# A change to a kernel

A Trainium2 kernel in Tile for eight cores. Each change is traced through the code before it is run; then its result is given, and at the end why.

## The inputs

From the reference program:

~~~python
D_MODEL = 1024
BATCH = 1
SEQ = 512
DEPTH = 2
N_MEM = 256
HEAD_DIM = 64
ROPE_DIM = HEAD_DIM // 4
ROPE_THETA = 500000.0
RMS_EPS = 1e-6
N_TOK_HEADS = 12
N_MEM_HEADS = 4
MIX_WIDTH = (N_TOK_HEADS + N_MEM_HEADS) * HEAD_DIM
MEM_Q = N_MEM_HEADS * HEAD_DIM
D_FF = ((8 * D_MODEL // 3 + 255) // 256) * 256
Q_BLOCK = 128
DSA_KV_RANK = 128
DSA_NOPE = HEAD_DIM - ROPE_DIM
IDX_HEADS = 8
IDX_DIM = 64
DSA_TOPK_MAX = 256
DSA_COLS = [N_TOK_HEADS * HEAD_DIM, DSA_KV_RANK, ROPE_DIM,
            IDX_HEADS * IDX_DIM, IDX_DIM, IDX_HEADS, MEM_Q]
NSA_GROUPS = 2
NSA_HPG = N_TOK_HEADS // NSA_GROUPS
CMP_LEN = 32
CMP_STRIDE = 16
CMP_HIDDEN = 128
SLC_LEN = 64
SLC_TOP_MAX = 16
WIN = 512
NSA_Q_BLOCK = 64
FORCE_SCORE = 1e9
NSA_KV = NSA_GROUPS * HEAD_DIM
NSA_COLS = [N_TOK_HEADS * HEAD_DIM, NSA_KV, NSA_KV, NSA_KV, NSA_KV, NSA_KV, NSA_KV,
            N_TOK_HEADS * 3, MEM_Q]
N_A = (DEPTH + 1) // 2
N_B = DEPTH // 2
kernel_name = "hybrid_dsa_nsa_memory_trunk"
def setup_float32(seed: int = 0) -> dict:
    key = jax.random.key(0)
    ks = jax.random.split(key, 24)
    def w(k, shape, fan_in):
        return jax.random.normal(k, shape, jnp.float32) * fan_in ** -0.5
    def gain(k, shape):
        return 1.0 + 0.02 * jax.random.normal(k, shape, jnp.float32)
    return {
        "x": jax.random.normal(ks[0], (BATCH, SEQ, D_MODEL), jnp.float32),
        "mem": jax.random.normal(ks[1], (BATCH, N_MEM, D_MODEL), jnp.float32),
        "attn_norm": gain(ks[2], (DEPTH, D_MODEL)),
        "mem_norm": gain(ks[3], (DEPTH, D_MODEL)),
        "ffn_norm": gain(ks[4], (DEPTH, D_MODEL)),
        "final_norm": gain(ks[5], (D_MODEL,)),
        "dsa_w_in": w(ks[6], (N_A, D_MODEL, sum(DSA_COLS)), D_MODEL),
        "dsa_ckv_norm": gain(ks[7], (N_A, DSA_KV_RANK)),
        "dsa_w_uk": w(ks[8], (N_A, DSA_KV_RANK, DSA_NOPE), DSA_KV_RANK),
        "dsa_w_uv": w(ks[9], (N_A, DSA_KV_RANK, HEAD_DIM), DSA_KV_RANK),
        "nsa_w_in": w(ks[10], (N_B, D_MODEL, sum(NSA_COLS)), D_MODEL),
        "nsa_cmp_pos_k": 0.1 * jax.random.normal(ks[11], (N_B, CMP_LEN, HEAD_DIM), jnp.float32),
        "nsa_cmp_pos_v": 0.1 * jax.random.normal(ks[12], (N_B, CMP_LEN, HEAD_DIM), jnp.float32),
        "nsa_cmp_k_w1": w(ks[13], (N_B, CMP_LEN * HEAD_DIM, CMP_HIDDEN), CMP_LEN * HEAD_DIM),
        "nsa_cmp_k_w2": w(ks[14], (N_B, CMP_HIDDEN, HEAD_DIM), CMP_HIDDEN),
        "nsa_cmp_v_w1": w(ks[15], (N_B, CMP_LEN * HEAD_DIM, CMP_HIDDEN), CMP_LEN * HEAD_DIM),
        "nsa_cmp_v_w2": w(ks[16], (N_B, CMP_HIDDEN, HEAD_DIM), CMP_HIDDEN),
        "mem_w_kv": w(ks[17], (DEPTH, D_MODEL, 2 * MEM_Q), D_MODEL),
        "w_o": w(ks[18], (DEPTH, MIX_WIDTH, D_MODEL), MIX_WIDTH),
        "ffn_w_in": w(ks[19], (DEPTH, D_MODEL, 2 * D_FF), D_MODEL),
        "ffn_w_down": w(ks[20], (DEPTH, D_FF, D_MODEL), D_FF),
    }
def setup_float32(seed=0):
    import zlib
    import numpy as np
    out = dict(_drawn_inputs(seed))
    spreads = {}
    factors = {'attn_norm': 2.761,
     'mem_norm': 8.0,
     'ffn_norm': 2.759,
     'final_norm': 7.303,
     'dsa_ckv_norm': 8.0,
     'nsa_cmp_pos_k': 8.0,
     'nsa_cmp_pos_v': 8.0}
    for name, (base, spread) in spreads.items():
        noise = np.random.default_rng([zlib.crc32(name.encode()), seed]).standard_normal(out[name].shape)
        drawn = base * np.exp(spread * noise) if base else spread * noise
        out[name] = __import__('jax').numpy.asarray(drawn.astype(out[name].dtype))
    for name, factor in factors.items():
        out[name] = (out[name] * factor).astype(out[name].dtype)
    return out
def setup_inputs():
    return {k: jnp.asarray(v).astype(jnp.bfloat16) for k, v in setup_float32(0).items()}
~~~

## The kernel

This version passes the check below. Parts that the changes do not touch are left out, as marked.

~~~python
import math
import numpy as np
import ml_dtypes
from concourse import mybir
import concourse.bass as bass
from concourse.kernels.custom_comms.mesh import tile_mesh_allgather_device, tile_mesh_alltoall_device
F32 = mybir.dt.float32
BF = mybir.dt.bfloat16
H16 = mybir.dt.float16
ACT = mybir.ActivationFunctionType
ALU = mybir.AluOpType
AX = mybir.AxisListType
# ... lines 13 to 29 left out
        for half in range(2):
# ... lines 31 to 50 left out
def kernel(tc, ins, outs):
    nc = tc.nc
    V, S, P, T, Y = nc.vector, nc.scalar, nc.gpsimd, nc.tensor, nc.sync
# ... lines 54 to 57 left out
    d_tabT = nc.inline_tensor(n_tabT, name="tabT")
    d_rot = nc.inline_tensor(n_rot, name="rot")
    d_idf = nc.inline_tensor(eye, name="idf")
    rows = np.arange(768)
# ... lines 62 to 67 left out
    with tc.sbuf_pool(name="sb", bufs=1) as sb, tc.sbuf_pool(name="rot", bufs=2) as rot, tc.sbuf_pool(name="rot3", bufs=3) as rot3, \
# ... lines 69 to 72 left out
        def po(shape, dt=F32):
            return ps1.tile(shape, dt, name="o", tag="o")
        def px(shape, dt=F32):
            return ps1.tile(shape, dt, name="x", tag="x")
        def pt(shape, dt=F32):
            return ptile("t", shape, dt)
        def pS():
            return ptile("S", [128, 2, 512], F32)
        def sbt(name, shape, dt=F32, tag=None):
            return sb.tile(shape, dt, name=name, tag=tag or name)
        warm = sbt("warm", [1, 2])
        V.memset(warm[:], 0.0)
        S.activation(out=warm[:], in_=warm[:], func=ACT.Exp)
# ... lines 86 to 92 left out
        S.dma_start(out=idf[:], in_=d_idf[:])
        load_x(Y, 0)
        S.dma_start(out=gall[0:16, :], in_=ins["attn_norm"].rearrange("a (k p) -> (a k) p", p=128))
# ... lines 96 to 101 left out
        S.dma_start(out=tab2[:], in_=d_tab[bass.ds(pid, 1)].rearrange("o u c -> (o u) c"))
# ... lines 103 to 124 left out
        tabT = sbt("tabT", [128, 2, 64])
# ... lines 126 to 129 left out
        V.tensor_copy(out=idb[:], in_=idf[:])
        idh = sbt("idh", [128, 128], H16)
        V.tensor_copy(out=idh[:], in_=idf[:])
# ... lines 133 to 139 left out
        V.tensor_tensor(out=istk[:], in0=idf[:, 0:64], in1=idf[:, 64:128], op=ALU.add)
        i2 = sbt("i2", [64, 128], H16)
        for half in range(2):
# ... lines 143 to 163 left out
        V.tensor_copy(out=gT[:, 0:16], in_=gps[:])
# ... lines 165 to 167 left out
        V.tensor_tensor(out=xgf[:], in0=xps[:], in1=gbc(0, 64), op=ALU.mult)
        xhl = sbt("xhl", [128, 8, 128], BF)
        S.copy(out=xhl[:, :, 0:64], in_=xgf[:])
        V.tensor_tensor(out=xhl[:, :, 64:128], in0=xgf[:], in1=xhl[:, :, 0:64], op=ALU.subtract)
        ss0 = sbt("ss0", [64, 1])
        junk = sbt("junk", [128, 1024], BF)
        S.activation(out=junk[0:64, :], in_=xt[:], func=ACT.Square, accum_out=ss0[:])
        V.tensor_scalar(out=ss0[:], in0=ss0[:], scalar1=1.0 / 1024, scalar2=EPS, op0=ALU.mult, op1=ALU.add)
# ... lines 176 to 178 left out
        V.tensor_scalar(out=rs8[:], in0=rs0[0:64, :], scalar1=0.125, scalar2=None, op0=ALU.mult)
        xT = sbt("xT0", [128, 8, 64], F32, "xr0")
        S.copy(out=xT[:], in_=xps[:])
        x16 = sbt("x16", [128, 8, 64], H16)
        V.tensor_copy(out=x16[:], in_=xgf[:])
# ... lines 184 to 194 left out
        V.tensor_scalar(out=c1[:], in0=c1[:], scalar1=rs0[:], scalar2=None, op0=ALU.mult)
# ... lines 196 to 198 left out
        S.copy(out=ks[:, 0], in_=kin_)
        V.tensor_tensor(out=ks[:, 1], in0=kin_, in1=ks[:, 0], op=ALU.subtract)
# ... lines 201 to 204 left out
        V.tensor_copy(out=kiT[:], in_=kps[:].rearrange("p a t -> p (a t)"))
# ... lines 206 to 209 left out
        S.copy(out=gT[:, 16:56], in_=gps2[:, 16:56])
# ... lines 211 to 231 left out
        V.tensor_scalar(out=sg[:], in0=c1[:, 208:216], scalar1=0.0, scalar2=2.0, op0=ALU.is_ge, op1=ALU.mult)
        V.tensor_scalar(out=sg[:], in0=sg[:], scalar1=-1.0, scalar2=None, op0=ALU.add)
        wabs = sbt("wabs", [64, 8])
        V.scalar_tensor_tensor(out=wabs[:], in0=c1[:, 208:216], scalar=8 ** -0.5 * 64 ** -0.5, in1=sg[:], op0=ALU.mult, op1=ALU.mult)
        V.tensor_scalar(out=wabs[:], in0=wabs[:], scalar1=rs0[:], scalar2=None, op0=ALU.mult)
# ... lines 237 to 242 left out
        V.tensor_tensor(out=qi[:], in0=qi[:], in1=wabs[:].unsqueeze(2).to_broadcast([64, 8, 64]), op=ALU.mult)
        qs = sbt("qs", [64, 8, 2, 64], H16)
        S.copy(out=qs[:, :, 0, :], in_=qi[:])
        V.tensor_tensor(out=qs[:, :, 1, :], in0=qi[:], in1=qs[:, :, 0, :], op=ALU.subtract)
# ... lines 247 to 250 left out
        S.copy(out=qiT[:], in_=qps[:].rearrange("p h d -> p (h d)"))
# ... lines 252 to 254 left out
        for half in range(2):
# ... lines 256 to 258 left out
        V.tensor_tensor(out=Wd[:], in0=istk[:].unsqueeze(1).to_broadcast([128, 4, 64]), in1=wsel[:].unsqueeze(2).to_broadcast([128, 4, 64]), op=ALU.mult)
        ss2 = sbt("ss2", [64, 1])
        S.activation(out=junk[0:64, 0:128], in_=c1[:, 0:128], func=ACT.Square, accum_out=ss2[:])
        rs2 = sbt("rs2", [64, 1])
        V.tensor_scalar(out=rs2[:], in0=ss2[:], scalar1=1.0 / 128, scalar2=EPS, op0=ALU.mult, op1=ALU.add)
        rsqrt(rs2[:], rs2[:], 1)
        ckn = sbt("ckn", [64, 128], H16)
        V.scalar_tensor_tensor(out=ckn[:], in0=c1[:, 0:128], scalar=rs2[:], in1=gck[:], op0=ALU.mult, op1=ALU.mult)
# ... lines 267 to 269 left out
        S.copy(out=ckT[:], in_=cps[:])
# ... lines 271 to 273 left out
        V.tensor_copy(out=kv16[:, 16:128], in_=kvp[:])
# ... lines 275 to 278 left out
        S.copy(out=pay[:], in_=kvt[:])
# ... lines 280 to 285 left out
        S.copy(out=kvm[:], in_=mq[:])
        kvmA = sbt("kvmA", [128, 8, 256], H16)
        tile_mesh_allgather_device(tc, kvmA[:], kvm[:], "R p f -> S p R f", replica_groups=GROUPS)
        cb = sbt("cb", [64, 512])
        V.tensor_scalar(out=cb[:], in0=posr2[0:64, 0:512], scalar1=tab[:, 32:33], scalar2=NEG, op0=ALU.is_gt, op1=ALU.mult)
        cb2 = sbt("cb2", [128, 256])
        V.tensor_scalar(out=cb2[:], in0=posr2[:, 0:256], scalar1=tab2[:, 33:34], scalar2=NEG, op0=ALU.is_gt, op1=ALU.mult)
# ... lines 293 to 300 left out
            r = rot3.tile([128, 2, 512], H16, name="R%d" % hp, tag="npT" if hp % 2 else "npp")
# ... lines 302 to 305 left out
        for half in range(2):
# ... lines 307 to 311 left out
        for half in range(2):
# ... lines 313 to 319 left out
        S.copy(out=sp1[:], in_=sps[:])
# ... lines 321 to 335 left out
        S.activation(out=q16[:, 0:512], in_=p3[0:64, 0, :], func=ACT.Identity, scale=rs8[:])
        S.activation(out=q16[:, 512:1024], in_=p3[0:64, 1, :], func=ACT.Identity, scale=rs8[:])
# ... lines 338 to 343 left out
        S.copy(out=qT[:], in_=qtp[:].rearrange("d h t -> d t h"))
# ... lines 345 to 353 left out
        def f_scores(tile):
            tile["sp"] = pS()
            tile["scores"](tile["sp"])
        def f_reduce(tile):
            subs, n, nr, sp = tile["subs"], len(tile["subs"]), tile["rows"], tile["sp"]
            mn = rot3.tile([128, 2, 2], F32, name="amn")
            nk = subs[0][1]
            V.tensor_reduce(out=mn[0:nr, :, 0:n], in_=sp[0:nr, :, 0:n * nk].rearrange("p s (m k) -> p s m k", m=n), axis=AX.X, op=ALU.max, negate=True)
            tile["mn"] = mn
        def f_exp(tile):
            nr, sp, mn = tile["rows"], tile["sp"], tile["mn"]
            pp = rot3.tile([128, 2, 512], H16, name="npp", tag="npp")
            ls = rot3.tile([128, 2, 2], F32, name="als")
            for s in range(2):
                for m, (off, nk) in enumerate(tile["subs"]):
                    S.activation(out=pp[0:nr, s, off:off + nk], in_=sp[0:nr, s, off:off + nk], func=ACT.Exp, bias=mn[0:nr, s, m:m + 1], accum_out=ls[0:nr, s, m:m + 1])
            tile["pp"], tile["ls"] = pp, ls
        def f_diag(tile):
            n, nr, ls = len(tile["subs"]), tile["rows"], tile["ls"]
            rl = rot3.tile([128, 2, 2], F32, name="arl")
            V.reciprocal(out=rl[0:nr, :, 0:n], in_=ls[0:nr, :, 0:n])
            D = rot3.tile([128, 2, 2, 128], H16, name="nD", tag="nD")
            gate = tile.get("gate")
            for s in range(2):
                for m in range(n):
                    if gate is not None:
                        V.tensor_scalar(out=D[0:nr, s, m, 0:nr], in0=idh[0:nr, 0:nr], scalar1=rl[0:nr, s, m:m + 1], scalar2=gate[:, s, m:m + 1], op0=ALU.mult, op1=ALU.mult)
                    elif s or tile.get("shadow"):
                        S.activation(out=D[0:nr, s, m, 0:nr], in_=idh[0:nr, 0:nr], func=ACT.Copy, scale=rl[0:nr, s, m:m + 1])
                    else:
                        V.tensor_scalar(out=D[0:nr, s, m, 0:nr], in0=idh[0:nr, 0:nr], scalar1=rl[0:nr, s, m:m + 1], scalar2=None, op0=ALU.mult)
            tile["D"] = D
        def f_T(tile):
            pp, D, nr = tile["pp"], tile["D"], tile["rows"]
            tile["tp"] = []
            for s in range(2):
                tp = pt([128, 4, 128])
                nb = 0
                for m, (off, nk) in enumerate(tile["subs"]):
                    for b in range(nk // 128):
                        T.matmul(tp[:, nb, 0:nr], lhsT=pp[0:nr, s, off + 128 * b:off + 128 * b + 128], rhs=D[0:nr, s, m, 0:nr], start=True, stop=True)
                        nb += 1
                tile["tp"].append((tp, nb))
        def f_copy(tile):
            nr = tile["rows"]
            pT = rot3.tile([128, 2, 4, 128], H16, name="npT", tag="npT")
            for s, (tp, nb) in enumerate(tile["tp"]):
                (S.copy if s or tile.get("shadow") else V.tensor_copy)(out=pT[:, s, 0:nb, 0:nr], in_=tp[:, 0:nb, 0:nr])
            tile["pT"] = pT
        def f_pv(tile):
            tile["pv"](tile["pT"])
        def stage_a(tile):
            f_scores(tile)
            f_reduce(tile)
            f_exp(tile)
            f_diag(tile)
        def stage_b(tile):
            f_T(tile)
            f_copy(tile)
            f_pv(tile)
# ... lines 414 to 418 left out
                if "before" in tile:
                    tile["before"]()
# ... lines 421 to 425 left out
        def mem_tile(l, qmv, oT, vm):
            b0 = 64 * l
            if l:
                qm = qmv
            else:
                mt = pt([128, 4, 64], H16)
                for h in range(4):
                    T.transpose(mt[b0:b0 + 64, h, :], qmv[:, 64 * h:64 * h + 64], idh[0:64, 0:64])
                qm = sbt("qm%d" % l, [128, 4, 64], H16)
                S.copy(out=qm[b0:b0 + 64], in_=mt[b0:b0 + 64])
            def scores(sp):
                for h in range(4):
                    c = 64 * (h % 2)
                    T.matmul(sp[c:c + 64, h // 2, 0:256], lhsT=qm[b0:b0 + 64, h, :], rhs=kvmA[b0:b0 + 64, h, :], start=True, stop=True)
            def pv(pT):
                op = pt([128, 2, 128])
                for pr in range(2):
                    for c in range(2):
                        T.matmul(op[:, pr, :], lhsT=vm[:, c, 2 * pr:2 * pr + 2, :].rearrange("p a d -> p (a d)"), rhs=pT[:, pr, c, :], start=c == 0, stop=c == 1)
                for half in range(2):
                    b = 64 * half
                    S.copy(out=oT[b:b + 64, 6:8, :], in_=op[b:b + 64, :, b:b + 64])
            return {"subs": ((0, 256),), "same": 2, "rows": 128, "scores": scores, "pv": pv}
        oT0 = sbt("oT0", [128, 8, 64], H16)
        vm0 = mem_values(0)
        mt0 = mem_tile(0, q16[:, 768:1024], oT0, vm0)
        vm1 = mem_values(1)
        def gate(dst, src):
            P.tensor_copy(out=dst, in_=src)
# ... lines 455 to 457 left out
        def load_wo(l, after):
            w = sbt("wo%d" % l, [128, 8, 1024], BF, "wo")
            gate(w[0:1, 0, 0:1], after)
            Y.dma_start(out=w[:], in_=ins["w_o"][l].rearrange("(k p) c -> p k c", p=128))
            wo.append(w)
        def load_ffn(l, after):
            g = sbt("wg%d" % l, [128, 2, 8, 352], BF, "wg")
            d = sbt("wd%d" % l, [128, 3, 1024], BF, "wd")
            for gu in range(2):
                gate(g[0:1, gu, 0, 0:1], after)
            gate(d[0:1, 0, 0:1], after)
            gate(d[0:1, 2, 0:1], after)
# ... lines 470 to 475 left out
            wg.append(g)
            wd.append(d)
        load_wo(0, kvAll[0:1, 0, 0:1])
        load_ffn(0, kvmA[0:1, 0, 0:1])
        wn = sbt("wn", [128, 8, 1828], BF, "win")
# ... lines 481 to 484 left out
        gate(wn[0:1, 0, 768:769], kvmA[0:1, 0, 0:1])
        Y.dma_start(out=wn[:, :, 768:1572], in_=wv[:, :, 768:1572])
        for kv, nm in enumerate(("k", "v")):
            Y.dma_start(out=w2[:, kv, :], in_=ins["nsa_cmp_%s_w2" % nm][0])
            Y.dma_start(out=pe[:, kv, :], in_=ins["nsa_cmp_pos_%s" % nm][0])
        def load_w1(after):
            for kv in range(2):
                gate(w1[0:1, kv, 0, 0:1], after)
            for kv, nm in enumerate(("k", "v")):
                Y.dma_start(out=w1[:, kv], in_=ins["nsa_cmp_%s_w1" % nm][0].rearrange("(q p) h -> p q h", p=128))
        def load_wn(after):
            for c in (0, 1572):
                gate(wn[0:1, 0, c:c + 1], after)
            Y.dma_start(out=wn[:, :, 0:768], in_=wv[:, :, 0:768])
            Y.dma_start(out=wn[:, :, 1572:1828], in_=wv[:, :, 1572:1828])
        HS = (slice(0, 32), slice(32, 64))
        def rstd(sq, n, nm, pp=px):
            sp = pp([64, 1])
            for k in range(8):
                T.matmul(sp[0:n, :], lhsT=sq[:, k, :], rhs=onesb[:], start=k == 0, stop=k == 7)
            rs = sbt(nm + "rs", [64, 1])
            V.tensor_scalar(out=rs[0:n, :], in0=sp[0:n, :], scalar1=1.0 / 1024, scalar2=EPS, op0=ALU.mult, op1=ALU.add)
# ... lines 507 to 510 left out
        def warmup(src, rhs, n):
            wp = pt([64, 512])
            m = src.shape[-1]
            for _ in range(n):
                T.matmul(wp[0:m, 0:rhs.shape[-1]], lhsT=src, rhs=rhs, start=True, stop=True)
        def mix(l, h, oT, xin, defer=False, before=None):
            pp = px([128, 8, 32])
            for m in range(8):
                for kk in range(8):
                    T.matmul(pp[:, m, :], lhsT=wo[l][:, kk, 128 * m:128 * m + 128], rhs=oT[:, kk, HS[h]], start=kk == 0, stop=kk == 7)
# ... lines 521 to 524 left out
            V.tensor_tensor(out=xa[:], in0=xin, in1=pp[:], op=ALU.add)
# ... lines 526 to 532 left out
            def scales():
                pq = pt if defer else px
# ... lines 535 to 539 left out
                if h:
                    r128 = sbt("r128%d" % l, [128, 32], F32, "r128")
                    S.copy(out=r128[:], in_=rs[:])
# ... lines 543 to 547 left out
                else:
                    hN = sbt("f%d1h" % l, [128, 320], BF, "fh1")
                    S.copy(out=hN[:, 256:288], in_=rs[:])
# ... lines 551 to 554 left out
            elif defer:
                late0.append(scales)
# ... lines 557 to 563 left out
        def ffn_send(l, h, hA):
            a = sbt("a%d%d" % (l, h), [128, 3, 256], BF, "ffa%d" % h)
            for c in range(3):
                n = 128 if c < 2 else 96
                gp = pS()
                for gu in range(2):
                    for k in range(8):
                        mm_ = T.matmul(gp[0:n, gu, 0:256], lhsT=wg[l][:, gu, k, 128 * c:128 * c + n], rhs=hA[:, :, k, :], start=k == 0, stop=k == 7)
# ... lines 572 to 576 left out
                V.tensor_tensor(out=gr[0:n], in0=gp[0:n, 0, 0:256].rearrange("p (r t) -> p r t", t=32), in1=rb, op=ALU.mult)
# ... lines 578 to 580 left out
                V.tensor_tensor(out=ur[0:n], in0=gp[0:n, 1, 0:256].rearrange("p (r t) -> p r t", t=32), in1=rb, op=ALU.mult)
# ... lines 582 to 584 left out
            for mm in range(4):
                dp = (px if mm % 2 else po)([128, 2, 256])
# ... lines 587 to 591 left out
                src = dp[:].rearrange("p q (s u) -> p s q u", u=32)
                (S.copy if mm % 2 else V.tensor_copy)(out=part[:, :, 2 * mm:2 * mm + 2, :], in_=src)
# ... lines 594 to 596 left out
        def ffn_recv(l, h, xa, part, rcv):
            if h and not l:
                warmup(part[:, 0, 0, :], wd[l][:, 0, 0:512], 12)
            yp = pt([128, 8, 32])
# ... lines 601 to 608 left out
        vp = pt([128, 4, 64], H16)
        for i in range(4):
            T.transpose(vp[:, i], vN[64:128, i].rearrange("d r p -> d (r p)"), idh[64:128, 64:128])
        S.copy(out=Vd[:], in_=vp[:].unsqueeze(2).to_broadcast([128, 4, 2, 64]))
# ... lines 613 to 615 left out
        V.tensor_scalar(out=mc0[:], in0=posr2[0:64, 0:128], scalar1=tab[:, 32:33], scalar2=NEG, op0=ALU.is_gt, op1=ALU.mult)
        st = [None, None]
        def dsa_tile(iis):
            subs = []
            off = 0
            for i in iis:
                subs.append((off, 128 * i + 128))
                off += 128 * i + 128
            def scores(sp):
                for s in range(2):
                    for i, (o, nk) in zip(iis, subs):
                        cols = slice(192 * i + 96 * s, 192 * i + 96 * s + 96)
                        T.matmul(sp[0:96, s, o:o + nk], lhsT=qTf[:, cols], rhs=kn[:, 0:i + 1], start=True, stop=False)
                        T.matmul(sp[0:96, s, o:o + nk], lhsT=edt[:, cols], rhs=Mb[:, 0:nk] if i else mc0[:], start=False, stop=True)
            def pv(pT):
                if iis[0] % 2 == 0:
                    OO.append(po([128, 2, 2, 96]))
                for s in range(2):
                    n = 0
                    for i in iis:
                        for b in range(i + 1):
                            T.matmul(OO[i // 2][:, i % 2, s, :], lhsT=Vd[:, b].rearrange("p a d -> p (a d)"), rhs=pT[:, s, n, 0:96], start=b == 0, stop=b == i)
                            n += 1
            return {"subs": tuple(subs), "same": iis[0] + 1 if len(iis) == 1 else 0, "rows": 96, "scores": scores, "pv": pv}
        def dsa_half(h):
            Of = OO[h][:].rearrange("p a s n -> p (a s n)")
            for par in range(2):
                b = 64 * par
                src = Of[b:b + 64, :].rearrange("d (t hp q) -> d hp t q", hp=6, q=2)[:, :, :, par]
                (S.copy if par else V.tensor_copy)(out=oT0[b:b + 64, 0:6, HS[h]], in_=src)
            st[h] = mix(0, h, oT0, xT[:, :, HS[h]])
# ... lines 647 to 649 left out
        mvp = pt([64, 128])
        T.matmul(mvp[:], lhsT=idf[64:128, 64:128], rhs=m8[64:128, :], start=True, stop=True)
        mg = sbt("mg", [64, 128])
        V.tensor_tensor(out=mg[:], in0=mvp[:], in1=m8[0:64, ::-1], op=ALU.max)
        thr = sbt("thr", [64, 1])
        V.tensor_reduce(out=thr[:], in_=mg[:], axis=AX.X, op=ALU.min)
        V.tensor_scalar(out=thr[:], in0=thr[:], scalar1=-1e29, scalar2=None, op0=ALU.max)
        Mb = sbt("Mb", [64, 512], BF)
        V.tensor_scalar(out=Mb[:], in0=sc[:], scalar1=thr[:], scalar2=NEG, op0=ALU.is_lt, op1=ALU.mult)
# ... lines 659 to 663 left out
        pr = []
        for h in range(2):
            pr.append(ffn_send(0, h, st[h][1]))
            if h:
                pass
            else:
                load_wn(pr[0][1][0:1, 0, 0:1])
        rc = sbt("rc", [128, 2, 8, 10], H16)
        for kv in range(2):
            for half in range(2):
                pp = pt([128, 32], BF)
                T.transpose(pp[64 * half:64 * half + 64, :], pe[:, kv, :], idb[0:32, 0:32])
                for ab in range(2):
                    S.copy(out=rc[64 * half:64 * half + 64, kv, :, 8 + ab],
                           in_=pp[64 * half:64 * half + 64, :].rearrange("d (ab p h) -> d ab p h", ab=2, h=2)[:, ab, :, half])
        mcb = sbt("mcb", [128, 544], BF)
        V.tensor_scalar(out=mcb[:], in0=posr2[:], scalar1=tab2[:, 32:33], scalar2=NEG, op0=ALU.is_gt, op1=ALU.mult)
        xb = [ffn_recv(0, h, st[h][0], *pr[h]) for h in range(2)]
        def layer1():
            hn = sbt("hn", [128, 8, 64], H16)
            sq1 = sbt("sq1", [128, 8, 64], BF)
            for h in range(2):
                gained(hn[:, :, HS[h]], xb[h][:], 1)
                S.activation(out=sq1[:, :, HS[h]], in_=xb[h][:], func=ACT.Square)
            def projT(dst, cols, src):
                for k in range(8):
                    T.matmul(dst, lhsT=cols(k), rhs=src[:, k, :], start=k == 0, stop=k == 7)
            def wcol(lo, n):
                return lambda k: wn[:, k, lo:lo + n]
            rs1 = rstd(sq1, 64, "n1")
            dg = sbt("n1dg", [64, 64])
            V.tensor_scalar(out=dg[:], in0=idf[0:64, 0:64], scalar1=rs1[:], scalar2=None, op0=ALU.mult)
            kvp1 = pt([128, 4, 64])
            qc = pS()
            mr = pS()
# ... lines 699 to 709 stand in the diff
            def bc(ap, n):
                return ap.unsqueeze(1).to_broadcast([128, n, 64])
            hn2 = sbt("hn2", [128, 8, 64], H16)
            P.tensor_tensor(out=hn2[:], in0=hn[:], in1=bc(rsB[:], 8), op=ALU.mult)
# ... lines 714 to 719 stand in the diff
            for g in range(2):
                for par in range(2):
                    S.copy(out=qw[64 * g:64 * g + 64].rearrange("p t (c q) -> p q c t", q=2)[:, par],
                           in_=qc[64 * par:64 * par + 64, g, 0:192].rearrange("p (c t) -> p c t", t=64))
            ta = sbt("rka1", [128, 2, 64])
            V.tensor_tensor(out=ta[:], in0=payk, in1=bc(tabT[:, 0], 2), op=ALU.mult)
            tb = sbt("rkb1", [128, 2, 64])
            V.tensor_tensor(out=tb[:], in0=kr[:], in1=bc(tabT[:, 1], 2), op=ALU.mult)
# ... lines 728 to 739 stand in the diff
            qTr_ = sbt("qTr", [128, 64, 6], H16)
            qa = sbt("rqa1", [128, 64, 6], F32, "xgf")
            V.tensor_tensor(out=qa[:], in0=qw[:], in1=qb(tabR[:, 0]), op=ALU.mult)
            qs_ = sbt("rqb1", [128, 64, 6], F32, "junk")
            V.tensor_tensor(out=qs_[:], in0=mr[:, 0, 0:384].rearrange("p (t j) -> p t j", j=6), in1=qb(tabR[:, 1]), op=ALU.mult)
# ... lines 745 to 761 stand in the diff
                        src = ccv[64 * g:64 * g + 64, kv].rearrange("d (i p h) -> d p i h", i=4, h=2)[:, :, :, half]
                        S.copy(out=rc[64 * half:64 * half + 64, kv, :, 4 * g:4 * g + 4], in_=src)
            gsb = sbt("gsb", [64, 36])
            S.activation(out=gsb[:], in_=gp[:], func=ACT.Tanh, scale=0.5)
            V.tensor_scalar(out=gsb[:], in0=gsb[:], scalar1=0.5, scalar2=0.5, op0=ALU.mult, op1=ALU.add)
            gd = dr.tile([2, 384, 3], F32, name="gd")
            for g in range(2):
                Y.dma_start(out=gd[g].rearrange("(t j) b -> t (j b)", j=6), in_=gsb[:, 18 * g:18 * g + 18])
            grow = sbt("grow", [96, 2, 4, 3])
# ... lines 771 to 780 stand in the diff
                    for q in range(8):
                        T.matmul(ap_[:, kv, ab, :], lhsT=w1[:, kv, 8 * ab + q, :], rhs=rc[:, kv, q, :], start=q == 0, stop=q == 7)
            AB = sbt("AB", [128, 2, 2, 10])
            V.tensor_copy(out=AB[:], in_=ap_[:])
            ABA = sbt("ABA", [128, 8, 40], F32, "qit")
            tile_mesh_allgather_device(tc, ABA[:], AB[:].rearrange("p a b c -> p (a b c)"), "R p f -> S p R f", replica_groups=GROUPS)
            load_wo(1, ABA[0:1, 0, 0:1])
# ... lines 788 to 794 stand in the diff
                b0 = 64 * g
# ... lines 796 to 828 stand in the diff
                vp = pt([128, 4, 128], H16)
                for i in range(4):
                    T.transpose(vp[:, i], vN1[:, br, i].rearrange("d r p -> d (r p)"), idh[:])
                for hh in range(2):
# ... lines 833 to 842 stand in the diff
            gxs = {}
            pre = sbt("pre", [128, 2, 8, 8])
            P.memset(pre[:], 0.0)
            def cmp_pre():
                ab = ABA[:].rearrange("p r (kv ab c) -> p r kv ab c", kv=2, ab=2)
                lo = ab[:, :, :, 0, 0:8].rearrange("p r kv m -> p kv m r")
                hi = ab[:, :, :, 1, 0:8].rearrange("p r kv m -> p kv m r")
                P.tensor_tensor(out=pre[:, :, :, 0:7], in0=lo[:, :, :, 0:7], in1=hi[:, :, :, 1:8], op=ALU.add)
                P.tensor_tensor(out=pre[:].rearrange("p kv (g i) r -> p kv g i r", g=2)[:, :, :, 0:3, 7],
                                in0=lo.rearrange("p kv (g i) r -> p kv g i r", g=2)[:, :, :, 0:3, 7],
                                in1=hi.rearrange("p kv (g i) r -> p kv g i r", g=2)[:, :, :, 1:4, 0], op=ALU.add)
                pf = pre[:].rearrange("p kv m r -> p kv (m r)")
                P.tensor_tensor(out=pf, in0=pf, in1=bia[:].unsqueeze(2).to_broadcast([128, 2, 64]), op=ALU.add)
                gx = sbt("gx", [128, 2, 64])
                P.tensor_tensor(out=gx[:], in0=pf, in1=pf, op=ALU.mult)
# ... lines 858 to 860 left out
            def cmp_act():
                S.activation(out=gxs["gx"][:], in_=gxs["gx"][:], func=ACT.Tanh, scale=math.sqrt(2 / math.pi))
            def cmp_gy():
                gx, pf = gxs["gx"], gxs["pf"]
                gy = sbt("gy", [128, 2, 2, 32], H16)
                V.scalar_tensor_tensor(out=gy[:].rearrange("p a g c -> p a (g c)"), in0=gx[:], scalar=1.0, in1=pf, op0=ALU.add, op1=ALU.mult)
                gxs["gy"] = gy
            def cmp_kv():
                gy = gxs["gy"]
                kcT = sbt("kcT", [128, 31], H16)
                vcd = sbt("vcd", [31, 2, 2, 64], H16)
                kq = px([128, 160])
                for g in range(2):
                    T.matmul(kq[64 * g:64 * g + 64, 0:31], lhsT=w2[:, 0, :], rhs=gy[:, 0, g, 0:31], start=True, stop=True)
                for g in range(2):
                    T.matmul(kq[0:31, 32 + 64 * g:96 + 64 * g], lhsT=gy[:, 1, g, 0:31], rhs=w2[:, 1, :], start=True, stop=True)
                S.activation(out=kcT[:], in_=kq[:, 0:31], func=ACT.Copy, scale=0.5)
                S.activation(out=vcd[:], in_=kq[0:31, 32:160].rearrange("p (g d) -> p g d", g=2).unsqueeze(2).to_broadcast([31, 2, 2, 64]), func=ACT.Copy, scale=0.5)
                gxs["k"], gxs["v"] = kcT, vcd
            pcT = sbt("pcT", [31, 2, 4, 96], H16)
            mn = sbt("cmn", [96, 8])
            pc = sbt("pc", [96, 8, 31])
            ls = sbt("cls", [96, 8])
            ph = sbt("ph", [96, 8, 31], H16)
            def cmp_scores():
                css = [px([128, 4, 32]), pt([128, 4, 32])]
                for g in range(2):
                    b0 = 64 * g
                    for i in range(4):
                        cols = slice(96 * i, 96 * i + 96)
                        T.matmul(css[g][0:96, i, 0:31], lhsT=qTc[b0:b0 + 64, cols], rhs=gxs["k"][b0:b0 + 64, :], start=True, stop=False)
                        T.matmul(css[g][0:96, i, 0:31], lhsT=ent[b0:b0 + 64, cols], rhs=mcb[b0:b0 + 64, 512:543], start=False, stop=True)
                for g in range(2):
                    gs = slice(4 * g, 4 * g + 4)
                    V.tensor_reduce(out=mn[:, gs], in_=css[g][0:96, :, 0:31], axis=AX.X, op=ALU.max, negate=True)
                    V.tensor_scalar(out=mn[:, gs], in0=mn[:, gs], scalar1=1e29, scalar2=None, op0=ALU.min)
                    V.tensor_tensor(out=pc[:, gs], in0=css[g][0:96, :, 0:31], in1=mn[:, gs].unsqueeze(2).to_broadcast([96, 4, 31]), op=ALU.add)
            def cmp_norm():
                V.tensor_reduce(out=ls[:], in_=pc[:], axis=AX.X, op=ALU.add)
                V.tensor_scalar(out=ls[:], in0=ls[:], scalar1=1e-30, scalar2=None, op0=ALU.max)
                V.reciprocal(out=ls[:], in_=ls[:])
                V.tensor_tensor(out=ls[:], in0=ls[:], in1=grow[:].rearrange("p g i b -> p (g i) b")[:, :, 0], op=ALU.mult)
                V.tensor_tensor(out=ph[:], in0=pc[:], in1=ls[:].unsqueeze(2).to_broadcast([96, 8, 31]), op=ALU.mult)
            def cmp_T():
                tcp = px([31, 8, 96], H16)
                for a in range(8):
                    T.transpose(tcp[:, a, :], ph[:, a, :], idh[0:96, 0:96])
                S.copy(out=pcT[:].rearrange("p g i n -> p (g i) n"), in_=tcp[:])
            oS = sbt("oS", [128, 1, 6, 64], F32, "xhl")
            def nsa_evac(h):
                for par in range(2):
# ... lines 912 to 918 stand in the diff
                    T.matmul(oc[:, g], lhsT=gxs["v"][:, g].rearrange("p a d -> p (a d)"),
                             rhs=pcT[:, g, 2 * h:2 * h + 2, :].rearrange("p a n -> p (a n)"), start=True, stop=True)
                return oc
            def nsa_add(h, oc):
                for par in range(2):
                    b = 64 * par
                    for g in range(2):
                        src = oc[b:b + 64, g].rearrange("d (t hp q) -> d hp t q", hp=3, q=2)[:, :, :, par]
# ... lines 927 to 975 stand in the diff
        with tc.manual_schedule(engines={mybir.EngineType.PE, mybir.EngineType.Activation, mybir.EngineType.DVE}):
            layer1()
        pr = [ffn_send(1, h, st1[h][1]) for h in range(2)]
        for h in range(2):
            xf = ffn_recv(1, h, st1[h][0], *pr[h])
            sq = sbt("fin%dsq" % h, [128, 8, 32], BF, "nsq%d" % h)
            S.activation(out=sq[:], in_=xf[:], func=ACT.Square)
            yg = sbt("yg%d" % h, [128, 8, 32], H16)
            gained(yg[:], xf[:], 6)
            yp = pt([32, 8, 128], H16)
            for k in range(8):
                T.transpose(yp[:, k, :], yg[:, k, :], idh[:])
            rsf = rstd(sq, 32, "fin%d" % h)
            y = sbt("y%d" % h, [32, 1024], BF)
# ... lines 990 to 996 left out
~~~

## The check

Each version is built for the chip and then run in the instruction-level simulator with its race detector on. The run must end, and the outputs must be finite and agree with the reference within bounds. A version can fail by a data race, a semaphore race, a deadlock, NaN or inf, wrong values, a read of memory that it has not written, or a refusal by the build. The simulator fills memory that was never written with NaN and refuses most reads of bytes that still belong to an earlier tile. Tile gives a tile its slot at its first write; tiles of one tag take their slots in the order in which the code first writes them, while other ready work may be reordered; a deadlock over slots is found when the kernel is built.

## Change 1, to the kernel above

~~~diff
--- before.py
+++ after.py
@@ -699,11 +699,9 @@
             ccv = mr[:, 1, 0:128].rearrange("p (a t) -> p a t", t=64)
             for b in range(4):
                 projT(kvp1[:, b, :], wcol(1024 + 128 * b, 128), hn)
-            for c in range(4):
-                projT(qc[:, c // 3, 64 * (c % 3):64 * (c % 3) + 64], wcol(128 * c, 128), hn)
             rb = px([128, 64])
             T.matmul(rb[:], lhsT=onesf[:], rhs=dg[:], start=True, stop=True)
-            for c in range(4, 6):
+            for c in range(6):
                 projT(qc[:, c // 3, 64 * (c % 3):64 * (c % 3) + 64], wcol(128 * c, 128), hn)
             rsB = sbt("rsB", [128, 64])
             S.copy(out=rsB[:], in_=rb[:])
@@ -714,6 +712,10 @@
             pay1 = sbt("pay1", [128, 4, 64], H16)
             V.tensor_tensor(out=pay1[:], in0=kvp1[:], in1=bc(rsB[:], 4), op=ALU.mult)
             payk = pay1[:].rearrange("p (b x) t -> p b x t", x=2)[:, :, 0]
+            rsB8 = sbt("rsB8", [128, 64])
+            V.tensor_scalar(out=rsB8[:], in0=rsB[:], scalar1=0.125, scalar2=None, op0=ALU.mult)
+            tabR = sbt("tabR", [128, 2, 64])
+            V.tensor_tensor(out=tabR[:], in0=tabT[:], in1=bc(rsB8[:], 2), op=ALU.mult)
             kr = pt([128, 2, 64])
             T.matmul(kr[:], lhsT=rotm[:], rhs=payk, start=True, stop=True)
             qw = sbt("qw", [128, 64, 6], H16)
@@ -728,12 +730,15 @@
             V.tensor_tensor(out=payk, in0=ta[:], in1=tb[:], op=ALU.add)
             kvA = sbt("kvA", [128, 8, 256], H16, "rcv")
             tile_mesh_allgather_device(tc, kvA[:], pay1[:].rearrange("p b t -> p (b t)"), "R p f -> S p R f", replica_groups=GROUPS)
-            rsB8 = sbt("rsB8", [128, 64])
-            V.tensor_scalar(out=rsB8[:], in0=rsB[:], scalar1=0.125, scalar2=None, op0=ALU.mult)
-            tabR = sbt("tabR", [128, 2, 64])
-            V.tensor_tensor(out=tabR[:], in0=tabT[:], in1=bc(rsB8[:], 2), op=ALU.mult)
             def qb(ap):
                 return ap.unsqueeze(2).to_broadcast([128, 64, 6])
+            for c in range(2):
+                projT(mr[:, 1, 128 + 64 * c:192 + 64 * c], wcol(1572 + 128 * c, 128), hn2)
+            for kv in range(2):
+                projT(ccv[:, kv], wcol(768 + 128 * kv, 128), hn2)
+            gp = pt([64, 36])
+            for k in range(8):
+                T.matmul(gp[:], lhsT=hn2[:, k, :], rhs=wn[:, k, 1536:1572], start=k == 0, stop=k == 7)
             T.matmul(mr[:, 0, 0:384], lhsT=rotm[:], rhs=qw[:].rearrange("p t j -> p (t j)"), start=True, stop=True)
             qTc_ = sbt("qTc", [128, 64, 6], H16)
             P.tensor_tensor(out=qTc_[:], in0=qw[:], in1=qb(rsB8[:]), op=ALU.mult)
@@ -745,17 +750,10 @@
             V.tensor_tensor(out=qTr_[:], in0=qa[:], in1=qs_[:], op=ALU.add)
             qTc = qTc_[:].rearrange("p t j -> p (t j)")
             qTr = qTr_[:].rearrange("p t j -> p (t j)")
-            for c in range(2):
-                projT(mr[:, 1, 128 + 64 * c:192 + 64 * c], wcol(1572 + 128 * c, 128), hn2)
-            for kv in range(2):
-                projT(ccv[:, kv], wcol(768 + 128 * kv, 128), hn2)
             qm1 = sbt("qm1", [128, 4, 64], H16)
             qmv_ = qm1[64:128].rearrange("p (c q) t -> p q c t", q=2)
             for par in range(2):
                 S.activation(out=qmv_[:, par], in_=mr[64 * par:64 * par + 64, 1, 128:256].rearrange("p (c t) -> p c t", t=64), func=ACT.Copy, scale=0.125)
-            gp = pt([64, 36])
-            for k in range(8):
-                T.matmul(gp[:], lhsT=hn2[:, k, :], rhs=wn[:, k, 1536:1572], start=k == 0, stop=k == 7)
             for kv in range(2):
                 for half in range(2):
                     for g in range(2):
@@ -771,10 +769,6 @@
             for g in range(2):
                 Y.dma_start(out=grow[:, g], in_=gd[g].rearrange("(a p) b -> p a b", p=96))
             oT1 = sbt("oT1", [128, 8, 64], H16)
-            mt1 = mem_tile(1, qm1, oT1, vm1)
-            f_scores(mt1)
-            f_reduce(mt1)
-            f_exp(mt1)
             ap_ = px([128, 2, 2, 10])
             for kv in range(2):
                 for ab in range(2):
@@ -788,7 +782,6 @@
             load_ffn(1, ABA[0:1, 0, 0:1])
             bia = sbt("bia", [128, 2])
             V.tensor_tensor(out=bia[:], in0=AB[:, :, 0, 8], in1=AB[:, :, 1, 9], op=ALU.add)
-            f_diag(mt1)
             kvn = kvA[:].rearrange("d r (b i p) -> d b i r p", b=4, i=4)
             OG = []
             def nsa_score(dst, g, i, br):
@@ -796,33 +789,75 @@
                 cols = slice(96 * i, 96 * i + 96)
                 T.matmul(dst, lhsT=qTr[b0:b0 + 64, cols], rhs=kvn[b0:b0 + 64, 2 * br, 0:i + 1], start=True, stop=False)
                 T.matmul(dst[:, 128 * i:128 * i + 128], lhsT=ent[b0:b0 + 64, cols], rhs=mcb[b0:b0 + 64, 128 * i:128 * i + 128], start=False, stop=True)
-            def nsa_pv(pT, s, n, g, i, br):
+            def nsa_pv(pT, n, g, i, br):
                 for b in range(i + 1):
-                    T.matmul(OG[i // 2][:, g, i % 2, :], lhsT=Vn[:, br, b, g].rearrange("p a d -> p (a d)"), rhs=pT[:, s, n + b, 0:96], start=br + b == 0, stop=br == 1 and b == i)
-            def nsa_pair(i):
-                nk = 128 * i + 128
-                def scores(sp):
-                    for g in range(2):
-                        for br in range(2):
-                            nsa_score(sp[0:96, g, nk * br:nk * br + nk], g, i, br)
-                def pv(pT):
-                    if i == 0:
-                        OG.append(po([128, 2, 2, 96]))
-                    for g in range(2):
-                        for br in range(2):
-                            nsa_pv(pT, g, br * (i + 1), g, i, br)
-                return {"subs": ((0, nk), (nk, nk)), "same": i + 1, "rows": 96, "scores": scores, "pv": pv, "gate": grow[:, :, i, 1:3]}
-            def nsa_tile(g, i):
+                    T.matmul(OG[i // 2][:, g, i % 2, :], lhsT=Vn[:, br, b, g].rearrange("p a d -> p (a d)"), rhs=pT[:, n + b, 0:96], start=br + b == 0, stop=br == 1 and b == i)
+            def nsa_pair(g, i):
                 nk = 128 * i + 128
                 def scores(sp):
                     for br in range(2):
-                        nsa_score(sp[0:96, br, 0:nk], g, i, br)
+                        nsa_score(sp[0:96, nk * br:nk * br + nk], g, i, br)
                 def pv(pT):
-                    if g == 0 and i == 2:
+                    if i == 0 and g == 0:
                         OG.append(po([128, 2, 2, 96]))
                     for br in range(2):
-                        nsa_pv(pT, br, 0, g, i, br)
-                return {"subs": ((0, nk),), "same": i + 1, "rows": 96, "scores": scores, "pv": pv, "gate": grow[:, g, i, 1:3].unsqueeze(2)}
+                        nsa_pv(pT, br * (i + 1), g, i, br)
+                return {"n": 2, "nk": nk, "rows": 96, "scores": scores, "pv": pv, "gate": [grow[:, g, i, 1 + br:2 + br] for br in range(2)]}
+            def nsa_unit(g, i, br):
+                nk = 128 * i + 128
+                def scores(sp):
+                    nsa_score(sp[0:96, 0:nk], g, i, br)
+                def pv(pT):
+                    if g == 0 and i == 2 and br == 0:
+                        OG.append(po([128, 2, 2, 96]))
+                    nsa_pv(pT, 0, g, i, br)
+                return {"n": 1, "nk": nk, "rows": 96, "scores": scores, "pv": pv, "gate": [grow[:, g, i, 1 + br:2 + br]]}
+            mo = []
+            def mem_unit(pr):
+                def scores(sp):
+                    for c in range(2):
+                        T.matmul(sp[64 * c:64 * c + 64, 0:256], lhsT=qm1[64:128, 2 * pr + c, :], rhs=kvmA[64:128, 2 * pr + c, :], start=True, stop=True)
+                def pv(pT):
+                    if pr == 0:
+                        mo.append(po([128, 2, 128]))
+                    for c in range(2):
+                        T.matmul(mo[0][:, pr, :], lhsT=vm1[:, c, 2 * pr:2 * pr + 2, :].rearrange("p a d -> p (a d)"), rhs=pT[:, c, :], start=c == 0, stop=c == 1)
+                    if pr == 1:
+                        for half in range(2):
+                            b = 64 * half
+                            S.copy(out=oT1[b:b + 64, 6:8, :], in_=mo[0][b:b + 64, :, b:b + 64])
+                return {"n": 1, "nk": 256, "rows": 128, "scores": scores, "pv": pv, "gate": None}
+            banks = [pS(), pS()]
+            def u_scores(i):
+                u = units[i]
+                u["sp"] = banks[(i // 2) % 2][:, i % 2, :]
+                u["scores"](u["sp"])
+            def u_reduce(u):
+                n, nk, nr = u["n"], u["nk"], u["rows"]
+                u["mn"] = rot3.tile([128, 2], F32, name="amn")
+                V.tensor_reduce(out=u["mn"][0:nr, 0:n], in_=u["sp"][0:nr, 0:n * nk].rearrange("p (m k) -> p m k", m=n), axis=AX.X, op=ALU.max, negate=True)
+            def u_exp(u):
+                n, nk, nr = u["n"], u["nk"], u["rows"]
+                u["pp"] = rot3.tile([128, 512], H16, name="npp", tag="npp")
+                u["ls"] = rot3.tile([128, 2], F32, name="als")
+                for m in range(n):
+                    S.activation(out=u["pp"][0:nr, nk * m:nk * m + nk], in_=u["sp"][0:nr, nk * m:nk * m + nk], func=ACT.Exp, bias=u["mn"][0:nr, m:m + 1], accum_out=u["ls"][0:nr, m:m + 1])
+            def u_diag(u):
+                n, nr = u["n"], u["rows"]
+                rl = rot3.tile([128, 2], F32, name="arl")
+                V.reciprocal(out=rl[0:nr, 0:n], in_=u["ls"][0:nr, 0:n])
+                u["D"] = rot3.tile([128, 2, 128], H16, name="nD", tag="nD")
+                for m in range(n):
+                    V.tensor_scalar(out=u["D"][0:nr, m, 0:nr], in0=idh[0:nr, 0:nr], scalar1=rl[0:nr, m:m + 1], scalar2=u["gate"][m] if u["gate"] else None, op0=ALU.mult, **({"op1": ALU.mult} if u["gate"] else {}))
+            def u_T(u):
+                n, nk, nr = u["n"], u["nk"], u["rows"]
+                u["tp"] = pt([128, 4, 128])
+                for b in range(n * nk // 128):
+                    T.matmul(u["tp"][:, b, 0:nr], lhsT=u["pp"][0:nr, 128 * b:128 * b + 128], rhs=u["D"][0:nr, 128 * b // nk, 0:nr], start=True, stop=True)
+            def u_copy(u):
+                nb, nr = u["n"] * u["nk"] // 128, u["rows"]
+                u["pT"] = rot3.tile([128, 4, 128], H16, name="npT", tag="npT")
+                S.copy(out=u["pT"][:, 0:nb, 0:nr], in_=u["tp"][:, 0:nb, 0:nr])
             Vn = sbt("Vn", [128, 2, 4, 2, 2, 64], H16, "rcv2")
             vN1 = sbt("vN1", [128, 2, 4, 8, 16], H16, "qs")
             def values(br):
@@ -833,10 +868,14 @@
                     src = vp[:, 2 * hh:2 * hh + 2].rearrange("p i (g d) -> p (i g) d", g=2).unsqueeze(2).to_broadcast([128, 4, 2, 64])
                     dst = Vn[:, br, 2 * hh:2 * hh + 2].rearrange("p i g a d -> p (i g) a d")
                     (S.copy if hh else V.tensor_copy)(out=dst, in_=src)
-            tl = [mt1, nsa_pair(0), nsa_pair(1), nsa_tile(0, 2), nsa_tile(1, 2), nsa_tile(0, 3), nsa_tile(1, 3)]
-            f_scores(tl[1])
-            f_scores(tl[2])
-            f_reduce(tl[1])
+            units = [nsa_pair(0, 0), nsa_pair(1, 0), nsa_pair(0, 1), nsa_pair(1, 1), mem_unit(0), mem_unit(1)]
+            units += [nsa_unit(g, i, br) for i in (2, 3) for g in range(2) for br in range(2)]
+            for i in range(4):
+                u_scores(i)
+            u_reduce(units[0])
+            u_exp(units[0])
+            u_reduce(units[1])
+            u_diag(units[0])
             for br in range(2):
                 lo = 64 + 128 * br
                 P.tensor_copy(out=vN1[:, br], in_=kvA[:, :, lo:lo + 64].rearrange("d r (i p) -> d i r p", i=4))
@@ -912,7 +951,7 @@
                     b = 64 * par
                     for g in range(2):
                         src = OG[h][b:b + 64, g].rearrange("d a n -> d (a n)").rearrange("d (t hp q) -> d hp t q", hp=3, q=2)[:, :, :, par]
-                        (S.copy if par else V.tensor_copy)(out=oS[b:b + 64, 0, 3 * g:3 * g + 3, HS[h]], in_=src)
+                        V.tensor_copy(out=oS[b:b + 64, 0, 3 * g:3 * g + 3, HS[h]], in_=src)
             def nsa_oc(h):
                 oc = px([128, 2, 192])
                 for g in range(2):
@@ -927,49 +966,31 @@
                         hs = (slice(b, b + 64), slice(3 * g, 3 * g + 3), HS[h])
                         V.tensor_tensor(out=oT1[hs], in0=oS[hs[0], 0, hs[1], hs[2]], in1=src, op=ALU.add)
             cmp_pre()
-            n = len(tl)
-            f_exp(tl[1])
-            f_T(tl[0])
-            f_reduce(tl[2])
-            f_copy(tl[0])
-            f_diag(tl[1])
-            f_pv(tl[0])
-            f_scores(tl[3])
-            for k in range(1, n):
-                f_T(tl[k])
-                if k == 3:
-                    cmp_act()
+            n = len(units)
+            def cmp_exp():
+                S.activation(out=pc[:], in_=pc[:], func=ACT.Exp)
+                cmp_norm()
+            def mid():
+                nsa_add(0, nsa_oc(0))
+            extras = {0: [lambda: values(0)], 1: [lambda: values(1)], 4: [lambda: nsa_evac(0)], 5: [cmp_act], 6: [cmp_gy], 7: [cmp_kv], 8: [cmp_scores], 9: [cmp_exp], 11: [cmp_T], 12: [mid]}
+            for k in range(n):
+                u_T(units[k])
                 if k + 2 < n:
-                    f_reduce(tl[k + 2])
-                if k == 3:
-                    nsa_evac(0)
-                    cmp_gy()
+                    u_reduce(units[k + 2])
                 if k + 1 < n:
-                    f_exp(tl[k + 1])
-                f_copy(tl[k])
+                    u_exp(units[k + 1])
+                u_copy(units[k])
                 if k + 1 < n:
-                    f_diag(tl[k + 1])
-                if k + 3 < n:
-                    f_scores(tl[k + 3])
-                if k == 1:
-                    values(0)
-                    values(1)
-                if k == 3:
-                    cmp_kv()
-                if k == 4:
-                    cmp_scores()
-                if k == 5:
-                    S.activation(out=pc[:], in_=pc[:], func=ACT.Exp)
-                    cmp_norm()
-                if k == 6:
-                    oc = nsa_oc(0)
-                    nsa_add(0, oc)
-                f_pv(tl[k])
-                if k == 5:
-                    cmp_T()
+                    u_diag(units[k + 1])
+                if k + 4 < n:
+                    u_scores(k + 4)
+                if k:
+                    units[k - 1]["pv"](units[k - 1]["pT"])
+                for f in extras.get(k, ()):
+                    f()
+            units[-1]["pv"](units[-1]["pT"])
             nsa_evac(1)
-            oc = nsa_oc(1)
-            nsa_add(1, oc)
+            nsa_add(1, nsa_oc(1))
             st1[0] = mix(1, 0, oT1, xb[0][:], defer=True)
             st1[1] = mix(1, 1, oT1, xb[1][:], before=late0.pop)
         st1 = [None, None]
~~~

### Trace

1. The diff, hunk by hunk.
   - Hunk 1: the six `qc` projections run after the `rb` matmul. Touches `qc` (tag S) and `rb` (tag x).
   - Hunk 2: `rsB8` and `tabR` are computed earlier, on the vector engine.
   - Hunk 3: the `hn2` projections into `mr[:, 1]`, and `gp` (tag t), move ahead of the rotation matmul into `mr[:, 0]`.
   - Hunk 4: the same blocks leave their old places.
   - Hunks 5 and 6: `mt1`, its scores, reduce, exp and diag go.
   - Hunk 7: pairs and tiles become units of one PSUM bank each. New: `mem_unit`, `mo` (tag o), `banks` (two S tiles), and the `u_*` stages over rot3 tags `amn`, `npp`, `als`, `arl`, `nD`, `npT`.
   - Hunk 8: 14 units, four scores up front, reduce/exp/diag for unit 0.
   - Hunk 9: `nsa_evac` copies all on the vector engine.
   - Hunk 10: a new loop; pv trails by one trip, and `extras` hangs the side work on trips.

2. Hunks 1 to 4. `rb` needs `dg`, computed above it. `T.matmul(kr[:], ..., rhs=payk...)` follows `pay1`. `hn2` is written by `P.tensor_tensor(out=hn2[:]...)` before the moved projections read it, under the same name. `tabR` reads `tabT` and `rsB8`, both earlier. `gp` is a third t tile after `kvp1` and `kr`; does it wait on a read traced later? `kvp1` is read by `pay1` and `kr` by `tb`, both traced before `gp`. No cycle there.

3. `mr` accumulation. The moved projections write disjoint columns of the `mr[:, 1]` bank, each group finished before the next start. The rotation matmul writes the `mr[:, 0]` bank. The Trainium skill's PSUM page says `first_mm` clears bits over a bank and not data, so finished columns keep their values.

4. Score banks. `banks[(i // 2) % 2][:, i % 2, :]` gives unit 0 tile 0 half 0, unit 1 tile 0 half 1, unit 2 tile 1 half 0, unit 3 tile 1 half 1, and unit 4 unit 0's place again. Each half is 512 fp32, one bank. Does scores(4) overwrite unit 0 too soon? In trip 0, `u_scores(k + 4)` comes after exp of unit 0 (issued before the loop), the last read of that half. A middle trip, k=6: scores(10) uses unit 6's half, whose exp ran in trip 5. Last use, k=9: scores(13) over unit 9, whose exp ran in trip 8. The semaphores follow from these tracked accesses. `qc` and `mr`, the earlier S tiles, have their reads (`qw`, `qs_`, `qm1`, `rc`) traced before `banks` is first written.

5. Score shapes. For i=1 a pair has nk 256, so br 0 fills 0:256 and br 1 fills 256:512. The mask matmul adds into `dst[:, 128:256]` right after its own start, so the bits are set. `mem_unit` writes partitions 0-63 and 64-127 of one bank, separate quadrants, with heads `2 * pr + c` as in the old `h // 2`, `h % 2` split.

6. Tag o. If it has one slot, do `OG[0]`, `mo` and `OG[1]` collide? pv of units 0 to 3 runs in trips 1 to 4; `4: [lambda: nsa_evac(0)]` runs after pv(3) in trip 4. pv(4) in trip 5 first writes `mo`; pv(5) in trip 6 ends with the copies into `oT1`. pv(6) in trip 7 appends `OG[1]`. The order is release before first write each time, even with a single slot. `OG[1]` groups for one (g, i) come from neighbouring units br 0 and br 1, with no other start in that bank between them.

7. Rotating tiles. `npp` for unit k lives from exp (trip k-1) to `u_T` (trip k); `npT` from copy in trip k to pv in trip k+1. Three buffers are enough. `gate` slices are `[96, 1]` and match 96 rows; both `rl` and `gate` are F32 scalars.

8. Now the trailing pv against `Vn`. Who writes `Vn` before pv reads it? The only writes printed are in `values(br)`: `dst = Vn[:, br, 2 * hh:2 * hh + 2]...`, so `values(0)` fills the br 0 half and `values(1)` the br 1 half. No memset of `Vn` appears; the span from its `sbt` to the end of `values` is printed whole.

   The trips:
   - k=0: T(0), reduce(2), exp(1), copy(0), diag(1), scores(4); `if k:` is false, no pv; extras: `values(0)`.
   - k=1: T(1), reduce(3), exp(2), copy(1), diag(2), scores(5); then `units[k - 1]["pv"](units[k - 1]["pT"])`, which is pv(0); only after it `for f in extras.get(k, ()): f()` calls `values(1)`.

   Does pv(0) need the br 1 half? Unit 0 is `nsa_pair(0, 0)`, whose pv is `for br in range(2): nsa_pv(pT, br * (i + 1), g, i, br)`. With i=0, g=0:
   - br 0: lhsT is `Vn[:, 0, 0, 0]`, start true. Written by `values(0)`.
   - br 1: lhsT is `Vn[:, 1, 0, 0]`, start false, stop true. First written by `values(1)`, traced later.

   The matmul on the second line reads 128 columns of `Vn` that nothing has written.

9. Could scheduling rescue it? `layer1()` runs under `tc.manual_schedule` with PE, Activation and DVE, but rescue fails without that too: the read is traced before the write, so a dependency tracker makes the later `values(1)` copies wait for this read, never the read wait for them. The old code called `values(0)` and `values(1)` in trip 1 ahead of `f_pv(tl[1])`, the first NSA pv; `f_pv(tl[0])` before it was the memory tile and used `vm`. The new unit order puts NSA pairs first, so that cover is gone.

10. What lies in those bytes? `Vn` carries tag `"rcv2"` and takes its slot at the first write in `values(0)`. The half for br 1, 4 × 2 × 2 × 64 × 2 = 2048 bytes per partition, is therefore either bytes of the previous `rcv2` tile or memory never written. Which one depends on lines left out; either way the read is illegitimate. The simulator refuses the former and fills the latter with NaN.

11. Remaining extras. `cmp_act` in 5, `cmp_gy` 6, `cmp_kv` 7, `cmp_scores` 8, `cmp_exp` 9, `cmp_T` 11 and `mid` 12 keep producer before consumer, and each x tile is read before the next is written: `kq` by the copies in `cmp_kv`, `css[0]` inside `cmp_scores`, `tcp` in `cmp_T`. `css[1]` shares tag t with `u_T` tiles, which are copied in their own trip. `oS` is filled in trip 4 and used in trip 12; `nsa_evac(1)` follows the last pv. No slot cycle is seen that would stop the build first.

12. Weighing. The one fault found is certain on every schedule: pv(0) in trip 1 reads `Vn[:, 1, 0, 0]` before `values(1)` writes it. It should show first as a read of bytes not written under `Vn`, ahead of any comparison of values. A NaN in the output is the lesser alternative, if the slot's bytes were never touched and the read itself were let through. The forecast is a read of unwritten or stale memory.

Verdict before the run: it reads memory that it has not written, or goes out of bounds (chance of passing: 3 in 100).

### Result

The version read memory that it had not written, or went out of bounds.

~~~text
concourse.bass_interp.WorkerFailure: Worker process crashed during simulation: 1 (exit code 1), 2 (exit code 1), 3 (exit code 1), 4 (exit code 1), 5 (exit code 1), 6 (exit code 1), 7 (exit code 1), 8 (exit code 1)
Worker 1 raised RuntimeError: Attempt to read data for sbuf tensor Vn_1519 (id: 199) accessed memory that's potentially conflicting with
- rcv01_1192 (line 82, id: 167)
(The other workers' errors are in this exception's `raised`, and on stderr.)
~~~

## Trying a fix

Steps 8 to 10 found this fault. The message's read of `Vn_1519` is likely pv(0) in trip 1 taking `Vn[:, 1, 0, 0]` before `values(1)`; the bytes still belong to `rcv01_1192`, likely the earlier `rcv2` tile. A repair has to trace `values(1)` before that pv.

~~~diff
--- before.py
+++ after.py
@@ -973,5 +973,5 @@
             def mid():
                 nsa_add(0, nsa_oc(0))
-            extras = {0: [lambda: values(0)], 1: [lambda: values(1)], 4: [lambda: nsa_evac(0)], 5: [cmp_act], 6: [cmp_gy], 7: [cmp_kv], 8: [cmp_scores], 9: [cmp_exp], 11: [cmp_T], 12: [mid]}
+            extras = {0: [lambda: values(0), lambda: values(1)], 4: [lambda: nsa_evac(0)], 5: [cmp_act], 6: [cmp_gy], 7: [cmp_kv], 8: [cmp_scores], 9: [cmp_exp], 11: [cmp_T], 12: [mid]}
             for k in range(n):
                 u_T(units[k])
~~~

Both halves of `Vn` are now written in trip 0, and the first pv is traced in trip 1, so every later pv waits for its values. Both `vN1` halves are copied before the loop. The two `vp` tiles of tag t follow one another, each read by its copies before later t tiles need the slot, so no slot cycle is expected. A second fault in the reordered projections or the late units could have been hidden, but none is visible. Chance of passing: 87 in 100.

The patched version passed the check.

The run confirms that tracing both `values` calls in trip 0 cures the fault; the patched version was not run on a chip. It gives up the spread over two trips: the work of `values(1)` now stands ahead of `u_T` of unit 1. A call of `values(1)` before the loop, after the `vN1` copies, should serve as well, though it was not run. That `rcv01_1192` has tag `rcv2` rests on a left-out line, as the try's "likely" marks.

## Why change 1 failed

The deciding rule, that most reads of bytes still belonging to an earlier tile are refused, comes from the check's terms and the message. Before the change both `values` calls stood ahead of `f_pv(tl[1])`, the first pv to read `Vn`. A chip would be harmed too (not run): the matmul would use stale bytes as values for branch br 1, giving wrong attention output without an error.

The trace in hindsight. The forecast was right. Step 8 decided it by running trips 0 and 1 and finding pv(0) ahead of `values(1)`; step 9 rightly saw that the removed order had been the cover. The 2048 bytes of step 10 recount correctly.

Step 10 left open whether the bytes were another tile's or never written; the message settles it as another tile's. Step 6 took one slot for tag o as an assumption, and steps 2 and 11 reasoned about slots of tags t and x, whose pool sizes are not printed. The patched version keeps those lines and passes, and a deadlock over slots is found when the kernel is built, so these lines cause none.

To carry over. When a software-pipelined loop is reordered and side work moves into a per-trip table, list for each consumer the trip and place of its reads, and check that every part of the producer's tile that a read takes is written before that read.
